# A change to a kernel

A Trainium2 kernel in raw Bass. Each change is traced through the code before it is run; then its result is given, and at the end why.

## The inputs

From the reference program:

~~~python
D_MODEL = 1024
BATCH = 1
SEQ = 256
DEPTH = 2
N_A_LAYERS = DEPTH // 2
N_B_LAYERS = DEPTH - N_A_LAYERS
N_DENSE_LAYERS = (DEPTH + 1) // 2
N_MOE_LAYERS = DEPTH // 2
A_HEADS = 8
A_HEAD_DIM = D_MODEL // A_HEADS
A_WIDTH = A_HEADS * A_HEAD_DIM
A_CHUNK = 32
B_HEADS = 16
B_KV_HEADS = 4
B_GROUP = B_HEADS // B_KV_HEADS
B_HEAD_DIM = D_MODEL // B_HEADS
CMP_BLOCK = 32
CMP_STRIDE = 16
CMP_HIDDEN = 256
SEL_BLOCK = 32
N_SELECT = 8
WINDOW = 512
Q_BLOCK = 64
N_BRANCH = 3
D_FF = 2816
N_EXPERTS = 8
TOP_K = 2
D_FF_EXPERT = 3584
NORM_EPS = 1e-6
SEL_BIG = 1e9
TINY = 1e-30
kernel_name = "yoco_hgrn2_nsa_moe_trunk"
_drawn_inputs = setup_inputs
def setup_inputs(seed: int = 0) -> dict:
    key = jax.random.key(seed)
    ks = jax.random.split(key, 25)
    dh = B_HEAD_DIM
    kv_cols = 6 * B_KV_HEADS * dh
    nsa_cols = B_HEADS * dh + N_BRANCH * B_HEADS
    return {
        "x": _normal(ks[0], (BATCH, SEQ, D_MODEL), 1.0),
        "norm_mix": 1.0 + _normal(ks[1], (DEPTH, D_MODEL), 0.02),
        "norm_ffn": 1.0 + _normal(ks[2], (DEPTH, D_MODEL), 0.02),
        "hgrn_w_in": _normal(ks[3], (N_A_LAYERS, D_MODEL, 4 * A_WIDTH), D_MODEL ** -0.5),
        "hgrn_w_out": _normal(ks[4], (N_A_LAYERS, A_WIDTH, D_MODEL), A_WIDTH ** -0.5),
        "hgrn_g_norm": 1.0 + _normal(ks[5], (N_A_LAYERS, A_HEAD_DIM), 0.02),
        "hgrn_lb_logits": _normal(ks[6], (N_A_LAYERS, A_WIDTH), 0.5),
        "kv_norm": 1.0 + _normal(ks[7], (D_MODEL,), 0.02),
        "kv_w": _normal(ks[8], (D_MODEL, kv_cols), D_MODEL ** -0.5),
        "cmp_pos_k": _normal(ks[9], (CMP_BLOCK, dh), 0.1),
        "cmp_w1_k": _normal(ks[10], (CMP_BLOCK * dh, CMP_HIDDEN), (CMP_BLOCK * dh) ** -0.5),
        "cmp_w2_k": _normal(ks[11], (CMP_HIDDEN, dh), CMP_HIDDEN ** -0.5),
        "cmp_pos_v": _normal(ks[12], (CMP_BLOCK, dh), 0.1),
        "cmp_w1_v": _normal(ks[13], (CMP_BLOCK * dh, CMP_HIDDEN), (CMP_BLOCK * dh) ** -0.5),
        "cmp_w2_v": _normal(ks[14], (CMP_HIDDEN, dh), CMP_HIDDEN ** -0.5),
        "k_norm": 1.0 + _normal(ks[15], (N_BRANCH, dh), 0.02),
        "nsa_w_in": _normal(ks[16], (N_B_LAYERS, D_MODEL, nsa_cols), D_MODEL ** -0.5),
        "nsa_w_out": _normal(ks[17], (N_B_LAYERS, B_HEADS * dh, D_MODEL), (B_HEADS * dh) ** -0.5),
        "nsa_q_norm": 1.0 + _normal(ks[18], (N_B_LAYERS, dh), 0.02),
        "ffn_w_gu": _normal(ks[19], (N_DENSE_LAYERS, D_MODEL, 2 * D_FF), D_MODEL ** -0.5),
        "ffn_w_down": _normal(ks[20], (N_DENSE_LAYERS, D_FF, D_MODEL), D_FF ** -0.5),
        "moe_router": _normal(ks[21], (N_MOE_LAYERS, D_MODEL, N_EXPERTS), D_MODEL ** -0.5),
        "moe_w_gu": _normal(ks[22], (N_MOE_LAYERS, N_EXPERTS, D_MODEL, 2 * D_FF_EXPERT), D_MODEL ** -0.5),
        "moe_w_down": _normal(ks[23], (N_MOE_LAYERS, N_EXPERTS, D_FF_EXPERT, D_MODEL), D_FF_EXPERT ** -0.5),
    }
def setup_inputs(seed=0):
    import zlib
    import numpy as np
    out = dict(_drawn_inputs(seed))
    spreads = {}
    factors = {'hgrn_g_norm': 3.165,
     'kv_norm': 5.166,
     'cmp_pos_k': 5.886,
     'k_norm': 4.073,
     'nsa_q_norm': 8.0,
     'cmp_pos_v': 7.895}
    for name, (base, spread) in spreads.items():
        noise = np.random.default_rng([zlib.crc32(name.encode()), seed]).standard_normal(out[name].shape)
        drawn = base * np.exp(spread * noise) if base else spread * noise
        out[name] = __import__('jax').numpy.asarray(drawn.astype(out[name].dtype))
    for name, factor in factors.items():
        out[name] = (out[name] * factor).astype(out[name].dtype)
    return out
~~~

## The kernel

This version passes the check below. Parts that the changes do not touch are left out, as marked.

~~~python
from contextlib import ExitStack
import concourse.bass as bass
import numpy as np
from concourse import mybir
F32 = mybir.dt.float32
F32R = mybir.dt.float32r
BF16 = mybir.dt.bfloat16
U8 = mybir.dt.uint8
I32 = mybir.dt.int32
ALU = mybir.AluOpType
ACT = mybir.ActivationFunctionType
AX = mybir.AxisListType
P = 128
T, D = 256, 1024
TB, KD = T // P, D // P
NH_A, DH_A = 8, 128
NH, NG, GRP, DH = 16, 4, 4, 64
DA = DH + 2
FF, FFE, NE = 2816, 3584, 8
CB, CS, NCMP, CH = 32, 16, 15, 256
EPS, TINY, NEG = 1e-6, 1e-30, -1e30
SLOTS = 7
ARENA = 16384
ITEM = 4096
N_HGRN_IN, N_HGRN_OUT, N_GU, N_DOWN, N_KV, N_CMP, N_Q, N_OUT = 8, 2, 11, 6, 3, 2, 2, 2
I_HOUT = N_HGRN_IN
I_GU = I_HOUT + N_HGRN_OUT
I_DOWN = I_GU + N_GU
I_KV = I_DOWN + N_DOWN
I_CMP = I_KV + N_KV
# ... lines 31 to 37 stand in the diff
N_PLACE = ((6, 0), (6, 2), (0, 0), (0, 2), (1, 0), (1, 2), (6, 0))
N_PLACE_FREE = (2, 2, 4, 4, 6, 6, 4)
KV_BANK = (4, 5, 6, 7, 0, 1)
KT_BANK = (6, 7, 0, 1)
Q_BANK = (0, 1, 6, 7)
QT_BANK = ((4, 5), (2, 3), (4, 5), (4, 5))
UNITS = 12
OUT_BANK = (0, 1, 4, 5)
DOWN_BANK = (6, 7, 2, 3)
GROUPS = (3, 2, 3, 3, 3, 3, 4, 2)
RANK = (0, 6, 2, 3, 4, 5, 1, 7)
LAST = NE - 1
BEFORE = tuple(sum(GROUPS[:p]) for p in range(NE + 1))
CAPS = tuple(32 * g for g in GROUPS)
BASE = tuple(32 * g for g in BEFORE[:NE])
MAIN = 32 * BEFORE[NE]
SPILL_G = 3
SPILL_Y = (6, 7, 0)
# ... lines 56 to 68 stand in the diff
C_CMASK = C_KPOS + TB * 2
C_CPOS = C_CMASK + TB * 32
C_TIE = C_CPOS + 2
C_HALF = C_TIE + 64
C_EKEY = C_HALF + 8
C_TBL = C_EKEY + NE
C_ONE = C_TBL + 4 * NE
C_ALL = C_ONE + 1
LEVELS = [0, 1, 2, 4, 8, 16, 32, 64, 128]
MLEV = 8
G_MIX0, G_MIX1, G_FFN0, G_FFN1, G_KV, G_HG = 0, 8, 16, 24, 32, 40
R_GAIN = 41
G_ROWS = 48
GQ, GK = 0, 1
def constants():
# ... lines 84 to 105 left out
    for q in range(NE):
# ... lines 107 to 109 left out
        f[:, C_TBL + 2 * NE + q] = MAIN + SPILL * q - CAPS[q] - BASE[q]
# ... lines 111 to 119 left out
class Steps:
    def __init__(self, eng, sem):
        self.eng, self.sem, self.n, self.loop = eng, sem, 0, None
    def __call__(self, ins):
        self.n += 1
        ins.then_inc(self.sem, 1)
        self.eng.wait_ge(self.sem, self.n if self.loop is None else self.loop + self.n)
def trunk(nc, x, norm_mix, norm_ffn, hgrn_w_in, hgrn_w_out, hgrn_g_norm, kv_norm, kv_w,
# ... lines 128 to 130 left out
    with ExitStack() as ctx:
        def sb(name, shape, dt=F32):
            return ctx.enter_context(nc.sbuf_tensor(name, shape, dt))
        def sem(name):
            return ctx.enter_context(nc.semaphore(name))
        at0 = -(-nc.sbuf_base // 32) * 32
        ring = sb("ring", [P, SLOTS, ITEM])
        h = sb("h", [P, TB, D])
        at_xs = -(-nc.sbuf_base // 32) * 32
        xs = sb("xs", [P, TB, D])
# ... lines 141 to 151 left out
        bank = ctx.enter_context(nc.psum_tensor("bank", [P, 8, 512], F32))
        class Area:
            def __init__(self, at=0):
                self.at = at
            def __call__(self, *dims):
                n = int(np.prod(dims))
                v = arena[:, self.at:self.at + n]
                self.at += n
                assert self.at <= ARENA, self.at
                if len(dims) == 1:
                    return v
                names = "abcd"[:len(dims)]
                kw = {names[i]: dims[i] for i in range(1, len(dims))}
# ... lines 165 to 179 stand in the diff
        f_whi = [over(f"f_whi{n}", [P, QUART], at_arena + 4 * (ARENA - (n + 1) * QUART)) for n in range(F_PARTS)]
        assert 4 * N_GU * T + 2048 + F_PARTS * QUART <= ARENA
        n_arena = [over(f"n_arena{n}", [P, QUART], at_arena + 4 * at) for n, at in enumerate((5632, 6656, 9600, 10624))]
        n_xhi, n_xlo = over("n_xhi", [P, KD, T], at_arena), over("n_xlo", [P, KD, T], at_arena + 4 * 2048)
        q_xhi = ring_lo[6][:, 2 * QUART:4 * QUART].rearrange("p (k t) -> p k t", k=KD)
        q_xlo = ring_lo[0][:, 0:2 * QUART].rearrange("p (k t) -> p k t", k=KD)
        ident = cf[:, C_ID:C_ID + P]
        A = Area()
        a_q, a_k, a_c = A(NH_A, T), A(NH_A, T), A(NH_A, T)
        a_x, a_ql, a_kl = A(NH_A, T), A(NH_A, T), A(NH_A, T)
        a_st = A(2, TB, 4, P)
        a_v = A(TB, D)
        a_so = xT[:, 0:4, :].rearrange("p k t -> p (k t)").rearrange("p (g j t) -> p g j t", g=2, j=4)
        a_sg = ring[:, 5, 0:TB * D].rearrange("p (b n) -> p b n", b=TB)
# ... lines 194 to 206 left out
        b_cS = arena[:, A.at:A.at + 4 * P].rearrange("p (j t) -> p j t", j=4)
        b_cin = A(TB * D)[:, 0:CB * NG * NCMP].rearrange("p (j g c) -> p j g c", g=NG, c=NCMP)
        b_gate = A(TB, 48)
        U = A.at
# ... lines 211 to 243 left out
        assert A.at <= 6144
# ... lines 245 to 248 left out
        m_got = arena[:, 6144:8192].rearrange("p (j d) -> p j d", j=2), A(2, D)
# ... lines 250 to 255 left out
        x_rows = nc.dram_tensor("x_rows", [MAIN + NE * SPILL, D], F32, kind="Internal").ap()
        y_rows, z_rows = (nc.dram_tensor(name, [zero + 1, D], F32, kind="Internal").ap()
                          for name, zero in zip(("y_rows", "z_rows"), ZEROS))
        slot_full = [sem(f"slot_full{s}") for s in range(SLOTS)]
        q_used, q_hi, q_lo, f_x_ok, f_h_ok = (sem(n) for n in ("q_used", "q_hi", "q_lo", "f_x_ok", "f_h_ok"))
        x_in, const_in, gain_in, misc_in, wr_in = (sem(n) for n in ("x_in", "const_in", "gain_in", "misc_in", "wr_in"))
        gains_ps, gains_ok = sem("gains_ps"), sem("gains_ok")
        h_ready = sem("h_ready")
        ss_ready, rs_ready, xs_ready = sem("ss_ready"), sem("rs_ready"), sem("xs_ready")
        xT_ps, xT_dve, xT_act = sem("xT_ps"), sem("xT_dve"), sem("xT_act")
        proj_ready, f_logged, f_taken, key_ok, qv_taken = (
            sem(n) for n in ("proj_ready", "f_logged", "f_taken", "key_ok", "qv_taken"))
        dist_ready, fac_ready, ops_ready, pair_ps, pair_taken, zeroed = (
            sem(n) for n in ("dist_ready", "fac_ready", "ops_ready", "pair_ps", "pair_taken", "zeroed"))
        o_ps, osq_ready, oss_ready, ors_ready, on_ready, oT_ps, oT_act = (
            sem(n) for n in ("o_ps", "osq_ready", "oss_ready", "ors_ready", "on_ready", "oT_ps", "oT_act"))
        sg_ready, res_ps, oT_lo = sem("sg_ready"), sem("res_ps"), sem("oT_lo")
        v_hi, v_lo = sem("v_hi"), sem("v_lo")
        gu_ps, sl_ready, hm_ready, hT_ps, hT_ready = (
            sem(n) for n in ("gu_ps", "sl_ready", "hm_ready", "hT_ps", "hT_ready"))
        n3_ps, n3_dve, n3_act = (sem(n) for n in ("n3_ps", "n3_dve", "n3_act"))
        kv_ps, kv_sq, kv_ss, kv_rs, kv_norm_ok, kv_raw = (
            sem(n) for n in ("kv_ps", "kv_sq", "kv_ss", "kv_rs", "kv_norm_ok", "kv_raw"))
        kT_ps, kT_ready, cT_ps, cT_ready, cin_ready, hid_ps, hs_ready, hsT_ps, hid_ready, kvc_ps, kvc_ready = (
            sem(n) for n in ("kT_ps", "kT_ready", "cT_ps", "cT_ready", "cin_ready", "hid_ps", "hs_ready", "hsT_ps", "hid_ready", "kvc_ps", "kvc_ready"))
        kc_ss, kc_rs, kca_ready, kcT_ps, kcT_ready, pos_ps, pos_ready = (
            sem(n) for n in ("kc_ss", "kc_rs", "kca_ready", "kcT_ps", "kcT_ready", "pos_ps", "pos_ready"))
        gate_ps, gate_exp = sem("gate_ps"), sem("gate_exp")
        q_ps, q_sq, q_ss, q_rs, qa_ready, qT_ps, qT_ready = (
            sem(n) for n in ("q_ps", "q_sq", "q_ss", "q_rs", "qa_ready", "qT_ps", "qT_ready"))
        cs_ps, cs_shift, cs_exp, cs_taken, cp_ready, cpT_ps, cpT_ready = (
            sem(n) for n in ("cs_ps", "cs_shift", "cs_exp", "cs_taken", "cp_ready", "cpT_ps", "cpT_ready"))
        cs_out, csT_ps, heads_ps = sem("cs_out"), sem("csT_ps"), sem("heads_ps")
        s_ps, max_ready, p_ready, n_ready, pT_ps, pT_dve, pT_act, av_ps, heads_ok = (
# ... lines 290 to 304 stand in the diff
        S_SS, S_MS, S_RS = 0, 8, 16
        S_O = 32
        S_K = 96
        S_Q = 160
        S_C = 272
        S_CM = 288
        S_A = 400
        S_L = 456
        S_NEG = 450
        block = ctx.enter_context(nc.Block())
        def unit(u):
            return (0, u, None) if u < NG else (1, (u - NG) // 2, (u - NG) % 2)
        def score_banks(u):
# ... lines 318 to 323 left out
        def inverse(i, tb):
            at = S_SS + 3 * (2 * i + tb) + 2
            return small[:, at:at + 1]
        def slot(i):
            return ring[:, i % SLOTS, :]
        def halves(v, m):
            return v.rearrange("p n t -> p (n t)").rearrange("p (b w m) -> p b w m", w=2, m=m)
        def full(i):
            return 32 * (i // SLOTS + 1)
        def quarter_used(d):
            n, a = divmod(d, 4)
# ... lines 335 to 337 left out
        def quarter(d):
            s, a = (I_GU + d // 4) % SLOTS, slice(QUART * (d % 4), QUART * (d % 4) + QUART)
            return ring[:, s, a], ring_lo[s][:, a]
        def n_item(s):
            return I_KV + s // 4 if s < 4 * N_KV else I_Q + s // 4 - N_KV
        def n_quarter(s):
            i, a = n_item(s) % SLOTS, slice(QUART * (s % 4), QUART * (s % 4) + QUART)
            return ring[:, i, a], ring_lo[i][:, a]
# ... lines 346 to 359 left out
        def v_quarter(s):
            i, a = (4 + s // 4) % SLOTS, slice(QUART * (s % 4), QUART * (s % 4) + QUART)
            return ring[:, i, a], ring_lo[i][:, a], ring_lo[1 + s // 4][:, a]
        def o_quarter(s):
            i, a = 1 + s // 4, slice(QUART * (s % 4), QUART * (s % 4) + QUART)
            return ring[:, i, a], ring_lo[i][:, a], ring_lo[(6, 0)[s // 4]][:, a]
# ... lines 366 to 389 left out
        def products(p, ph):
            return 4 * BEFORE[p] + ph * GROUPS[p]
        turns = [(p, ph, g) for p in range(NE) for ph in range(5) for g in range(GROUPS[p])]
# ... lines 393 to 395 left out
        def bank_free(*turn):
            p, ph, g = turns[turns.index(turn) - 8]
            if ph == "P turned":
                return PT_ready, 1
            if ph == 4:
                return y_ready, BEFORE[p] + g + 1
            c, up = PHASES[ph]
            return (e_h if up else e_sl), 2 * BEFORE[p] + c * GROUPS[p] + g + 1
        def phase_of(s):
            ph = max(q for q in range(6) if FIRST[q] <= s)
            return ph, s - FIRST[ph]
        def ends_phase(s):
            return s + 1 in FIRST[1:5] or s + 1 == N_PART
        def part_used(n):
            p, s = divmod(n, N_PART)
            if s + 1 == N_PART:
                return y_ps, BEFORE[p + 1]
            if ends_phase(s):
                return e_ps, products(p, phase_of(s)[0] + 1)
            return w_free, (N_PART - 5) * p + sum(not ends_phase(q) for q in range(s + 1))
        E_ALL, T_ALL, F_ALL, S_ALL = 4 * BEFORE[NE], 2 * BEFORE[NE], (N_PART - 5) * NE, BEFORE[NE]
        Y_SENT = 64 * LAST
        @block.sync
        def _(sp):
            sp.dma_start(h[:, 0, :], x[0, 0:P, :]).then_inc(x_in, 16)
            sp.dma_start(h[:, 1, :], x[0, P:T, :]).then_inc(x_in, 16)
            i = 0
            def load(parts):
                nonlocal i
                if i >= SLOTS:
                    sp.wait_ge(*left(i - SLOTS))
                for dst, src in parts:
                    sp.dma_start(dst, src).then_inc(slot_full[i % SLOTS], 16)
# ... lines 429 to 434 left out
            for part in (1, 0, 2, 3):
                for c in range(2):
                    load(columns(w, part * D + c * 512))
# ... lines 438 to 457 left out
            sp.wait_ge(zero_made, 1)
            for a in range(2):
                sp.dma_start(x_rows[0:MAIN, :].rearrange("(n p) c -> p n c", n=8)[:, :, 512 * a:512 * a + 512],
                             b_zero[0:MAIN // 8, :].unsqueeze(1).broadcast_to([MAIN // 8, 8, 512])).then_inc(rows_zero, 16)
            for rows, zero in zip((y_rows, z_rows), ZEROS):
                sp.dma_start(rows[zero:zero + 1, :].rearrange("p (a c) -> p a c", a=2),
                             b_zero[0:1, :].unsqueeze(1).broadcast_to([1, 2, 512])).then_inc(rows_zero, 16)
            for c in range(N_OUT):
                load(columns(nsa_w_out[0], c * 512))
            assert i == I_MOE
            def weights(dst, s, e):
                ph, n = phase_of(s)
                if ph < 4:
                    c, up = PHASES[ph]
                    c0 = up * FFE + COLS[c]
                    src = moe_w_gu[0, bass.ds(e, 1), :, c0:c0 + 4 * WIDE[c]].rearrange("o (p k) c -> p (o k) c", k=KD)
                    return sp.dma_start(dst[:, 0:4 * WIDE[c]], src[:, n, :])
                c = ph - 4
                src = moe_w_down[0, bass.ds(e, 1), COLS[c]:COLS[c] + P * DEEP[c], :].rearrange(
                    "o (p b) c -> p (o b) c", b=DEEP[c])
                return sp.dma_start(dst.rearrange("p (b c) -> p b c", c=D), src[:, 2 * n:2 * n + 2, :])
            sp.wait_ge(q_ps, 4)
            e = 0
            for n in range(NE * N_PART):
                p, s = divmod(n, N_PART)
                if s == 0 and p:
# ... lines 484 to 496 stand in the diff
                sp.wait_ge(y_ps, BEFORE[NE])
                for i in range(SPILLS):
                    p = i * NE // SPILLS
                    e = sp.value_load(m_exp[0:1, p:p + 1], min_val=0, max_val=NE - 1)
                    for s in range(N_PART):
                        ph, n = phase_of(s)
                        if n == 0 and 1 <= ph <= 4:
                            sp.wait_ge(e_ps, E_ALL + 4 * SPILL_G * i + SPILL_G * ph)
                        if n == 0 and ph == 5:
# ... lines 506 to 512 stand in the diff
                sp.wait_ge(sc_taken, j + 1)
                sp.dma_start(out[0, P * tb:P * tb + P, 512 * half:512 * half + 512],
                             h[:, tb, 512 * half:512 * half + 512]).then_inc(out_done, 16)
            sp.wait_ge(out_done, 64)
        @block.gpsimd
        def _(pool):
            step = Steps(pool, pool_step)
            pool.dma_start(cf[:], const_f32).then_inc(const_in, 16)
            masks = arena[:, 2048:2048 + (MLEV + 1) * P]
            pool.wait_ge(const_in, 16)
            def inverse_rms(sums, n, width, got, count, told):
                pool.wait_ge(got, count)
# ... lines 525 to 528 left out
            def norm(i):
                for tb in range(TB):
                    inverse_rms(S_SS + 3 * (2 * i + tb), 1, D, ss_ready, 2 * i + tb + 1, rs_ready)
# ... lines 532 to 552 left out
            pool.memset(b_zero, 0.0).then_inc(zero_made, 1)
# ... lines 554 to 562 left out
            def bring(r0, G):
                for q in range(4):
                    pool.dma_start(m_x[32 * q:32 * q + 32, 0:G, :], rows(x_rows, r0, G, q)).then_inc(x_full, 16)
# ... lines 566 to 568 left out
            def put():
                for j in range(2):
                    for tb in range(TB):
                        n = TB * j + tb
                        pool.indirect_dma_start(x_rows, bass.IndirectOffsetOnAxis(m_idx[:, n:n + 1], 0),
                                                xs[:, tb, :], None).then_inc(x_put, 16)
            def brought(first, block):
                for tb in range(TB):
                    for j in range(2):
                        n = first + TB * j + tb
                        pool.indirect_dma_start(m_got[tb][:, j, :], None, block,
                                                bass.IndirectOffsetOnAxis(m_idx[:, n:n + 1], 0)).then_inc(y_got[tb], 16)
            pool.wait_ge(rows_zero, 64)
            pool.wait_ge(idx_ready, 1)
            pool.wait_ge(xs_ready, 4)
            put()
            pool.wait_ge(x_put, 64)
            for p in range(1, NE):
                if p >= 2:
                    pool.wait_ge(xt_ready, p - 1)
# ... lines 589 to 592 left out
            pool.wait_ge(idx_ready, 2)
# ... lines 594 to 596 left out
            with pool.If(most > 0):
                pool.wait_ge(xt_ready, LAST)
                step(pool.memset(m_x, 0.0))
                pool.dma_start(x_rows[MAIN:, :].rearrange("(n p) c -> p n c", p=P),
                               m_x.rearrange("p g c -> p (g c)").unsqueeze(1).broadcast_to([P, NE * SPILL // P, D])
                               ).then_inc(x_put, 16)
                pool.wait_ge(x_put, 80)
                put()
                pool.wait_ge(x_put, 144)
                for i in range(SPILLS):
                    at = slice(MAIN + 32 * SPILL_G * i, MAIN + 32 * SPILL_G * (i + 1))
                    pool.wait_ge(xt_ready, i + LAST)
                    bring(at, SPILL_G)
                    pool.wait_ge(y_ready, i * SPILL_G + (S_ALL + SPILL_G))
                    store(z_rows, slice(at.start - MAIN, at.stop - MAIN), SPILL_G)
                pool.wait_ge(y_out, Y_SENT + 64 * SPILLS)
                pool.wait_ge(sc_taken, 4)
                brought(8, z_rows)
        @block.scalar
        def _(act):
# ... lines 617 to 624 left out
            def squared(i, tb, count, junk=None):
# ... lines 626 to 629 left out
                act.activation(xs[:, tb, :] if junk is None else junk, h[:, tb, :], ACT.Square,
# ... lines 631 to 643 left out
            def weight_high(*ss):
                for s in ss:
                    i = 4 + s // 4
                    act.wait_ge(slot_full[i % SLOTS], full(i))
# ... lines 648 to 669 left out
            def out_high(s):
                i = I_HOUT + s // 4
                act.wait_ge(slot_full[i % SLOTS], full(i))
# ... lines 673 to 677 left out
            for n in range(9):
# ... lines 679 to 694 left out
                if n < 8:
                    act.wait_ge(proj_ready, 9 + n)
                    it, tb = divmod(n % 4, 2)
# ... lines 698 to 707 left out
            def o_turned(j):
                tb, grp = divmod(j, 2)
# ... lines 710 to 726 left out
            def round_to(n):
                for d in range(quarters[0], min(n, N_QUART)):
                    act.wait_ge(slot_full[(I_GU + d // 4) % SLOTS], full(I_GU + d // 4))
# ... lines 730 to 766 left out
            def weight_high(*ss):
                for s in ss:
                    i = n_item(s)
                    act.wait_ge(slot_full[i % SLOTS], full(i))
# ... lines 771 to 798 left out
            for j in range(6):
                it, tb = divmod(j, 2)
                if j == 1:
                    weight_high(6, 7)
                if j == 2:
# ... lines 804 to 808 left out
                    act.dma_start(b_wg, nsa_w_in[0, :, D:D + 48].rearrange("(k p) c -> p k c", p=P)).then_inc(wr_in, 16)
# ... lines 810 to 904 left out
            for b in range(KD):
                act.wait_ge(x_ps, b // 4 + 1)
                act.activation(m_xt[:, 0, 0:GROUPS[0], b, :],
                               bank[:, 7 - b // 4, CAPS[0] * (b % 4):CAPS[0] * (b % 4) + CAPS[0]].rearrange(
                                   "p (g t) -> p g t", t=32),
                               ACT.Copy, scale=gain[:, G_ROWS + b:G_ROWS + b + 1]).then_inc(x_act, 1)
# ... lines 911 to 913 left out
            def gated(g, b, c, made, taken):
                act.wait_ge(e_ps, made)
                act.wait_ge(e_h, taken)
                act.activation(m_sl[:, g, 0:WIDE[c]], bank[:, b, 0:WIDE[c]], ACT.Silu).then_inc(e_sl, 1)
# ... lines 918 to 921 left out
            for p in range(NE):
                G = GROUPS[p]
                for c in range(2):
# ... lines 925 to 927 left out
                    if p == LAST and c == 0:
                        act.wait_ge(PT_ps, 1)
                        act.activation(m_PT.rearrange("p g t -> p (g t)"), bank[:, bank_of(LAST, "P turned", 0), :], ACT.Copy).then_inc(PT_ready, 1)
# ... lines 931 to 934 left out
            with act.If(most > 0):
                act.wait_ge(sc_ps, 2)
                with act.Fori(0, SPILLS) as i:
                    act.activation(small[:, 506:507], cf[:, C_ONE:C_ONE + 1], ACT.Silu)
                    for c in range(2):
                        for g in range(SPILL_G):
                            gated(g, g, c, i * (4 * SPILL_G) + (E_ALL + 2 * c * SPILL_G + g + 1),
                                  i * (2 * SPILL_G) + (T_ALL + c * SPILL_G))
                    for g in range(SPILL_G):
                        result(g, SPILL_Y[g], i * SPILL_G + (BEFORE[NE] + g + 1), i * 64 + Y_SENT)
        @block.vector
        def _(dve):
# ... lines 947 to 1031 left out
            def rows_low(j):
                tb, grp = divmod(j, 2)
# ... lines 1034 to 1038 left out
            for j in range(4):
                tb, grp = divmod(j, 2)
# ... lines 1041 to 1070 left out
            def residual(first, j):
                tb, half = divmod(j, 2)
                dve.wait_ge(res_ps, first + j + 1)
                dst = h[:, tb, 512 * half:512 * half + 512]
                made = bank[:, DOWN_BANK[j] if first else j, :]
# ... lines 1076 to 1165 left out
            def key_turned(j):
                br, tb = divmod(j, 2)
# ... lines 1168 to 1299 left out
            def normalized(u):
# ... lines 1301 to 1306 left out
                if br is None:
# ... lines 1308 to 1321 left out
            def added(j):
                tb, half = divmod(j, 2)
# ... lines 1324 to 1336 left out
            dve.wait_ge(rows_zero, 64)
# ... lines 1338 to 1386 left out
                                   rs3.broadcast_to([P, TB, NE]), ALU.mult))
            mine, other = m_lg.unsqueeze(3).broadcast_to(wide4), m_lg.unsqueeze(2).broadcast_to(wide4)
            tie = cf[:, C_TIE:C_TIE + 64].rearrange("p (e j) -> p e j", e=NE).unsqueeze(1).broadcast_to(wide4)
            step(dve.tensor_tensor(m_cmp, other, mine, ALU.is_equal))
            step(dve.tensor_tensor(m_cmp, m_cmp, tie, ALU.mult))
            step(dve.tensor_tensor(m_cmp2, other, mine, ALU.is_gt))
            step(dve.tensor_tensor(m_cmp, m_cmp, m_cmp2, ALU.add))
            step(dve.tensor_reduce(m_cnt, m_cmp, AX.X, ALU.add))
            dve.tensor_scalar(sel_b[:, 0:TB * NE].rearrange("p (b e) -> p b e", b=TB), m_cnt, 2.0, None,
                              ALU.is_lt).then_inc(sel_ready, 1)
            step(dve.tensor_scalar(m_sel[:, 0:TB, :], m_cnt, 2.0, None, ALU.is_lt))
            dve.wait_ge(rank_ps, 1)
            step(dve.tensor_copy(m_ranks, bank[:, 5, 0:(TB + 1) * NE].rearrange("p (b e) -> p b e", e=NE)))
# ... lines 1400 to 1406 stand in the diff
            numbers = cf[:, C_IOTA:C_IOTA + NE]
            step(dve.scalar_tensor_tensor(m_key, m_all, float(NE), cf[:, C_EKEY:C_EKEY + NE], ALU.mult, ALU.add))
            wide8 = m_cmp2[:, 0, :, :]
            step(dve.tensor_tensor(wide8, m_key.unsqueeze(1).broadcast_to(square),
                                   m_key.unsqueeze(2).broadcast_to(square), ALU.is_gt))
            step(dve.tensor_reduce(m_at, wide8, AX.X, ALU.add))
            step(dve.tensor_tensor(m_Q, m_at.unsqueeze(2).broadcast_to(square),
                                   cf[:, C_TBL + 3 * NE:C_TBL + 4 * NE].unsqueeze(1).broadcast_to(square), ALU.is_equal))
            tables = cf[:, C_TBL:C_TBL + 3 * NE].rearrange("p (n q) -> p n q", n=3)
            step(dve.tensor_tensor(m_tab3, m_Q.unsqueeze(1).broadcast_to(cube),
                                   tables.unsqueeze(2).broadcast_to(cube), ALU.mult))
            step(dve.tensor_reduce(m_tab, m_tab3, AX.X, ALU.add))
            base, cap, jump = (m_tab[:, n, :].unsqueeze(1).broadcast_to(pair) for n in range(3))
# ... lines 1420 to 1425 left out
            dve.tensor_copy(m_idx[:, 0:4], m_pick.rearrange("p j b -> p (j b)")).then_inc(idx_ready, 1)
# ... lines 1427 to 1448 left out
            for n, kept, first in ((1, m_good, 0), (2, m_ov, MAIN)):
                zero = float(ZEROS[n - 1])
                step(dve.scalar_tensor_tensor(m_to, m_pick, -(zero + first), kept, ALU.add, ALU.mult))
# ... lines 1452 to 1455 left out
            last.then_inc(idx_ready, 1)
            dve.wait_ge(lg_exp, 1)
            step(dve.tensor_scalar(m_wt[:, 0, :], m_wt[:, 1, :], 1.0, None, ALU.add))
            step(dve.reciprocal(m_wt[:, 0, :], m_wt[:, 0, :]))
            step(dve.tensor_tensor(m_wt[:, 1, :], m_wt[:, 1, :], m_wt[:, 0, :], ALU.mult))
            step(dve.tensor_tensor(m_mix, m_wt, m_good, ALU.mult))
            step(dve.tensor_tensor(m_over, m_wt, m_ov, ALU.mult))
            step(dve.tensor_tensor(m_last, m_last, m_in, ALU.mult))
            step(dve.tensor_tensor(m_last, m_last, m_wt, ALU.mult))
            step(dve.tensor_tensor(m_w7, m_last[:, 0, :], m_last[:, 1, :], ALU.add))
            for tb in range(TB):
                last = dve.tensor_scalar(m_PW[:, tb, :, :, :],
# ... lines 1468 to 1474 stand in the diff
            def turned_rows(w, G, came):
                dve.wait_ge(x_full, came)
                step(dve.transpose(m_xt[:, w, 0:G, :, :], m_x[:, 0:G, :].rearrange("p g (a b) -> p g b a", b=KD)))
                dve.tensor_tensor(m_xt[:, w, 0:G, :, :], m_xt[:, w, 0:G, :, :],
                                  gain[:, G_ROWS:G_ROWS + KD].unsqueeze(1).unsqueeze(3).broadcast_to([P, G, KD, 32]),
                                  ALU.mult).then_inc(xt_ready, 1)
            def hidden(g, w, b, c, made, gate, turned, done):
                dve.wait_ge(e_ps, made)
                dve.wait_ge(e_sl, gate)
                if turned is not None:
                    dve.wait_ge(e_t, turned)
                dve.tensor_tensor(m_h[:, w, 0:WIDE[c]], m_sl[:, g, 0:WIDE[c]], bank[:, b, 0:WIDE[c]],
# ... lines 1487 to 1489 left out
                dve.transpose(m_t[c][:, g, :, :],
                              m_h[:, w, 0:WIDE[c]].rearrange("p (a b) -> p b a", b=DEEP[c])).then_inc(e_t, 1)
            for p in range(NE):
                G = GROUPS[p]
                for c in range(2):
                    for g in range(G):
                        n = products(p, 2 * c + 1) + g
                        at = 2 * BEFORE[p] + c * G + g
                        hidden(g, at % 2, bank_of(p, 2 * c + 1, g), c, n + 1, at + 1, at - 1 if at >= 2 else None,
# ... lines 1499 to 1510 left out
            for tb in range(TB):
                dve.wait_ge(sc_ps, tb + 1)
                for half in range(2):
                    dst = h[:, tb, 512 * half:512 * half + 512].rearrange("p (j c) -> p j c", j=2)
                    dve.tensor_tensor(dst, dst, bank[:, 4 * tb + 2 * half:4 * tb + 2 * half + 2, 0:256],
                                      ALU.add).then_inc(sc_taken, 1)
            dve.wait_ge(route_ready, 2)
            most = dve.value_load(flag[0:1, 0:1], min_val=0, max_val=T)
            with dve.If(most > 0):
                before = step.n
                with dve.Fori(0, SPILLS) as i:
                    step.n, step.loop = 0, i + before
                    dve.wait_ge(e_ps, i * (4 * SPILL_G) + E_ALL)
                    turned_rows(0, SPILL_G, i * 64 + (64 * NE))
                    for c in range(2):
                        for g in range(SPILL_G):
                            at = T_ALL + c * SPILL_G + g
                            hidden(g, at % 2, SPILL_G + g, c,
                                   i * (4 * SPILL_G) + (E_ALL + (2 * c + 1) * SPILL_G + g + 1),
                                   i * (2 * SPILL_G) + (at + 1), i * (2 * SPILL_G) + (at - 1),
                                   i * SPILL_G + BEFORE[NE])
                step.n, step.loop = before + SPILLS, None
# ... lines 1533 to 1538 left out
        def _(pe):
# ... lines 1540 to 1553 left out
            def arrived(i):
                pe.wait_ge(slot_full[i % SLOTS], full(i))
# ... lines 1556 to 1597 left out
            for n in range(9):
                if n < 8:
                    it, tb = divmod(n, 2)
# ... lines 1601 to 1619 left out
            def recurrent_out(j):
                tb, grp = divmod(j, 2)
# ... lines 1622 to 1629 left out
            def out_hgrn(j, a, kinds):
                tb, c = divmod(j, 2)
# ... lines 1632 to 1697 left out
            def down_quarter(f):
                wh, wl = parts(4 * N_GU + f, D)
                order = [(kind, tb, c) for kind in range(3) for tb in range(TB) for c in range(2)]
                if f == 2 * N_GU - 1:
                    order.sort(key=lambda at: at[1])
# ... lines 1703 to 1750 left out
            def shared(j):
                it, tb = divmod(j, 2)
# ... lines 1753 to 1857 left out
            def scores(u, js):
                tb, g, br = unit(u)
                dst = score_banks(u)
                for j in js:
                    if j % 2 == 0 and br is None:
                        mm(dst[:, j // 2, :], cb[:, 0:P], cb[:, 2 * P:3 * P].unsqueeze(1).broadcast_to([P, 4, P]),
                           start=True, stop=False)
                    if j % 2 == 0 and br is not None:
# ... lines 1866 to 1868 left out
                    k = b_kT[0:DA, 0:2, g, 0:P] if br is None else b_kT[0:DA, br, g, :]
# ... lines 1870 to 1880 left out
            def attend(u):
# ... lines 1882 to 1885 left out
                for x in range(2):
                    for par in range(2):
                        dst = heads_bank(g)[DH * par:DH * par + DH, :]
                        pT = b_pT[:, u % 2, :, :].rearrange("p (j a x) t -> p x a j t", j=2, a=2)[:, x, par, :, :]
                        v = b_v[:, x, 0, DH * g:DH * g + DH] if br is None else b_v[:, br, x, DH * g:DH * g + DH]
# ... lines 1891 to 1909 left out
            def out_half(j, ks=range(KD)):
                tb, c = divmod(j, 2)
# ... lines 1912 to 2014 left out
            pe.wait_ge(n3_act, 2)
            router(1, 0, 4)
            pe.wait_ge(h_ready, 12)
            turn_rows(1, 1, 4, 2)
            turn_rows(1, 2, 6, 2)
            pe.wait_ge(n3_dve, 2)
            router(1, 4, 2)
            pe.wait_ge(n3_dve, 3)
            router(1, 6, 2)
            pe.wait_ge(sel_ready, 1)
            tri, ones = cb[:, 3 * P:4 * P], cb[:, 4 * P:4 * P + 1].broadcast_to([P, P])
            mm(bank[:, 5, 0:24], tri, sel_b[:, :], start=True, stop=False)
# ... lines 2027 to 2033 stand in the diff
                              xs[:, tb, :].rearrange("p (a b) -> p b a", b=KD)[:, b, :], m_P[:, tb, :],
                              start=tb == 0, stop=tb == 1)
                if b % 4 == 3:
                    last.then_inc(x_ps, 1)
            def block_product(b, g, k, w, c, x):
                for j in range(4):
                    last = mm(bank[32 * j:32 * j + 32, b, 0:WIDE[c]], m_xt[:, x, g, k, :],
                              w[:, WIDE[c] * j:WIDE[c] * j + WIDE[c]], start=k == 0, stop=k == KD - 1)
                return last
            def row_product(y, g, b, w, c):
                for j in range(4):
# ... lines 2045 to 2059 stand in the diff
                        last = block_product(bank_of(p, ph, g), g, k, w, c, p % 2)
                        if k == KD - 1:
                            last.then_inc(e_ps, 1)
                    if k < KD - 1:
                        last.then_inc(w_free, 1)
# ... lines 2065 to 2071 stand in the diff
                                pe.wait_ge(*bank_free(p, 4, g))
                            if b == 0:
                                pe.wait_ge(e_t, 2 * BEFORE[p] + c * G + g + 1)
                            last = row_product(bank_of(p, 4, g), g, b, w, c)
                            if c and b == DEEP[1] - 1:
                                last.then_inc(y_ps, 1)
                    if not (c and i == parts - 1):
                        last.then_inc(w_free, 1)
            for p in range(NE):
                if p:
# ... lines 2082 to 2088 stand in the diff
                            last = tp(bank[:, bank_of(LAST, "P turned", 0), T * g + P * tb:T * g + P * tb + P],
                                      m_PW[:, tb, g, :, :].rearrange("p j t -> p (j t)"), ident)
                    last.then_inc(PT_ps, 1)
                wide(p, 1)
                wide(p, 2)
                wide(p, 3)
                down(p, 0)
                down(p, 1)
            pe.wait_ge(e_h, T_ALL)
            pe.wait_ge(y_ready, S_ALL)
            for tb in range(TB):
                for g in range(2):
                    for j in range(4):
# ... lines 2102 to 2104 left out
                last.then_inc(sc_ps, 1)
            pe.wait_ge(route_ready, 2)
            most = pe.value_load(flag[0:1, 0:1], min_val=0, max_val=T)
            with pe.If(most > 0):
                pe.wait_ge(sc_taken, 4)
                with pe.Fori(0, SPILLS) as i:
                    pe.wait_ge(xt_ready, i + (LAST + 1))
                    pe.wait_ge(y_ready, i * SPILL_G + S_ALL)
                    for ph, (c, up) in enumerate(PHASES):
                        pe.wait_ge(spill_full, i * (16 * N_PART) + 16 * FIRST[ph + 1])
                        if up:
                            pe.wait_ge(e_h, i * (2 * SPILL_G) + (T_ALL + c * SPILL_G))
                        else:
# ... lines 2118 to 2130 stand in the diff
                                    last.then_inc(y_ps, 1)
                        if c == 0:
                            last.then_inc(w_free, 1)
_INS = ["x", "norm_mix", "norm_ffn", "hgrn_w_in", "hgrn_w_out", "hgrn_g_norm", "kv_norm", "kv_w",
        "cmp_pos_k", "cmp_w1_k", "cmp_w2_k", "cmp_pos_v", "cmp_w1_v", "cmp_w2_v", "k_norm",
        "nsa_w_in", "nsa_w_out", "nsa_q_norm", "ffn_w_gu", "ffn_w_down", "moe_router", "moe_w_gu",
        "moe_w_down"]
def kernel(**inputs):
    import concourse.bacc as bacc
    from concourse.bass_utils import run_bass_kernel_spmd
    nc = bacc.Bacc("TRN2", target_bir_lowering=False, num_devices=1)
    arrays, args = {}, []
    for name in _INS:
# ... lines 2144 to 2148 left out
    args.append(nc.dram_tensor("out_h", (1, T, D), F32, kind="ExternalOutput").ap())
# ... lines 2150 to 2152 left out
~~~

## The check

Each version is built for the chip and then run in the instruction-level simulator with its race detector on. The run must end, and the outputs must be finite and agree with the reference within bounds. A version can fail by a data race, a semaphore race, a deadlock, NaN or inf, wrong values, a read of memory that it has not written, or a refusal by the build. The simulator fills memory that was never written with NaN and refuses most reads of bytes that still belong to an earlier tile.

## Change 1, to the kernel above

~~~diff
--- before.py
+++ after.py
@@ -31,7 +31,7 @@
 I_Q = I_CMP + N_CMP
 I_OUT = I_Q + N_Q
 I_MOE = I_OUT + N_OUT
-HALF, RAWS = ITEM // 2, 14
+HALF, RAWS, CHUNK = ITEM // 2, 18, 512
 QUART, F_PARTS = ITEM // 4, 3
 N_QUART = 4 * N_GU + FF // P
 N_VG = 17
@@ -56,13 +56,16 @@
 SPILL = T - min(CAPS)
 SPILLS = NE * SPILL // (32 * SPILL_G)
 ZEROS = (BASE[LAST], NE * SPILL)
-WIDE = (512, 384)
+WIDE = (384, 512)
 COLS = (0, 4 * WIDE[0])
 DEEP = (WIDE[0] // 32, WIDE[1] // 32)
 PHASES = ((0, 0), (0, 1), (1, 0), (1, 1))
-FIRST = (0, 8, 16, 24, 32, 40)
+FIRST = (0, 8, 16, 24, 32, 38)
 N_PART = 46
-assert 4 * sum(WIDE) == FFE and SPILL % (32 * SPILL_G) == 0
+SIZES = tuple(4 * WIDE[0] // CHUNK if q < 16 else 4 for q in range(N_PART))
+AROUND = SLOTS * ITEM // CHUNK
+TURN = sum(SIZES)
+assert 4 * sum(WIDE) == FFE and SPILL % (32 * SPILL_G) == 0 and TURN % AROUND == 0
 C_ID, C_IOTA, C_TRI = 0, 128, 256
 C_QPOS = 384
 C_KPOS = C_QPOS + TB * NH * 2
@@ -165,15 +168,21 @@
                 return v.rearrange(f"p ({' '.join(names)}) -> p {' '.join(names)}", **kw)
         def over(name, shape, at):
             return nc.alloc_sbuf_tensor_at(name, shape, F32R, offset=at)
-        def raw(r):
-            at = (ITEM + r * HALF) % (SLOTS * ITEM)
-            return ring[:, at // ITEM, at % ITEM:at % ITEM + HALF]
-        def raw_full(r):
-            return half_full[r // 2] if r % 2 else slot_full[(r // 2 + 1) % SLOTS]
-        def part_here(n):
-            r = n % RAWS
-            before = 0 if r % 2 else 2 * len(range((r // 2 + 1) % SLOTS, I_MOE, SLOTS))
-            return raw_full(r), 16 * (before + n // RAWS + 1)
+        def spill_part(r):
+            return ring[:, 1 + r // 2, HALF * (r % 2):HALF * (r % 2) + HALF]
+        def chunks(n):
+            p, q = divmod(n, N_PART)
+            first = TURN * p + sum(SIZES[:q])
+            return first, first + SIZES[q]
+        def ring_part(n):
+            first, last = (CHUNK * c + ITEM for c in chunks(n))
+            at = first % (SLOTS * ITEM)
+            assert at + last - first <= SLOTS * ITEM
+            return ring[:].rearrange("p s n -> p (s n)")[:, at:at + last - first]
+        def part_before(n):
+            first, last = (c - AROUND for c in chunks(n))
+            return max((m for m in range(max(0, n - RAWS - 1), n) if chunks(m)[0] < last and first < chunks(m)[1]),
+                       default=None)
         ring_lo = [over(f"ring_lo{n}", [P, ITEM], at0 + 4 * n * ITEM) for n in range(SLOTS)]
         f_xhi, f_xlo = over("f_xhi", [P, KD, T], at_xs), over("f_xlo", [P, KD, T], at_xT)
         f_hlo, f_hhi = over("f_hlo", [P, 2 * N_GU, T], at_arena), over("f_hhi", [P, 2 * N_GU, T], at_arena + 4 * (2 * N_GU * T + 2048))
@@ -290,15 +299,16 @@
             sem(n) for n in ("s_ps", "max_ready", "p_ready", "n_ready", "pT_ps", "pT_dve", "pT_act", "av_ps", "heads_ok"))
         lg_ps, lg_shift, lg_exp, sel_ready, rank_ps, route_ready = (
             sem(n) for n in ("lg_ps", "lg_shift", "lg_exp", "sel_ready", "rank_ps", "route_ready"))
-        half_full = [sem(f"half_full{s}") for s in range(SLOTS)]
+        SIGNALS = {0: 1, 1: 2, 2: 3, 3: 4, 4: 5, 13: 6, 16: 0}
+        part_full = [slot_full[SIGNALS[r]] if r in SIGNALS else sem(f"part_full{r}") for r in range(RAWS)]
         w_free, spill_full = sem("w_free"), sem("spill_full")
-        zero_made, rows_zero, idx_ready, P_ready, x_put, x_full, x_ps, x_act, xt_ready = (
-            sem(n) for n in ("zero_made", "rows_zero", "idx_ready", "P_ready", "x_put", "x_full", "x_ps", "x_act", "xt_ready"))
+        zero_made, rows_zero, idx_ready, x_put, x_full, x_ps, x_act, xt_ready = (
+            sem(n) for n in ("zero_made", "rows_zero", "idx_ready", "x_put", "x_full", "x_ps", "x_act", "xt_ready"))
         e_ps, e_sl, e_h, e_t, y_ps, y_ready, y_out = (
             sem(n) for n in ("e_ps", "e_sl", "e_h", "e_t", "y_ps", "y_ready", "y_out"))
         y_got = [sem(f"y_got{tb}") for tb in range(TB)]
-        PW_ready, PT_ps, PT_ready, sc_ps, sc_taken = (
-            sem(n) for n in ("PW_ready", "PT_ps", "PT_ready", "sc_ps", "sc_taken"))
+        PT_ps, PT_ready, sc_ps, sc_taken = (
+            sem(n) for n in ("PT_ps", "PT_ready", "sc_ps", "sc_taken"))
         out_done = sem("out_done")
         dve_step, act_step, pool_step = sem("dve_step"), sem("act_step"), sem("pool_step")
         init_ok, masks_ok, neg_ok = sem("init_ok"), sem("masks_ok"), sem("neg_ok")
@@ -484,13 +494,13 @@
                     if p == 1:
                         sp.wait_ge(route_ready, 1)
                     e = sp.value_load(m_exp[0:1, p:p + 1], min_val=0, max_val=NE - 1)
-                if n == 10:
+                if n == 13:
                     sp.wait_ge(res_ps, 11)
-                if n == 12:
+                if n == 16:
                     sp.wait_ge(res_ps, 12)
-                if n >= RAWS:
-                    sp.wait_ge(*part_used(n - RAWS))
-                weights(raw(n % RAWS), s, e).then_inc(raw_full(n % RAWS), 16)
+                if part_before(n) is not None:
+                    sp.wait_ge(*part_used(part_before(n)))
+                weights(ring_part(n), s, e).then_inc(part_full[n % RAWS], 16)
             sp.wait_ge(route_ready, 2)
             most = sp.value_load(flag[0:1, 0:1], min_val=0, max_val=T)
             with sp.If(most > 0):
@@ -506,7 +516,7 @@
                             sp.wait_ge(w_free, F_ALL + i + 1)
                         if n == 0 and ph == 0 and i:
                             sp.wait_ge(y_ps, BEFORE[NE] + SPILL_G * i)
-                        weights(raw(n), s, e).then_inc(spill_full, 16)
+                        weights(spill_part(n), s, e).then_inc(spill_full, 16)
                 sp.wait_ge(h_ready, 13)
             for j in range(4):
                 tb, half = divmod(j, 2)
@@ -1400,7 +1410,7 @@
             for tb in range(TB):
                 last = dve.tensor_scalar(m_P[:, tb, :], cf[:, C_IOTA:C_IOTA + CAPS[0]], m_pos[:, tb, 0:1],
                                          m_sel[:, tb, 0:1], ALU.is_equal, ALU.mult)
-            last.then_inc(P_ready, 1)
+            last.then_inc(sel_ready, 1)
             for j in range(2):
                 step(dve.tensor_scalar(m_one[:, j, :, :], m_cnt, float(j), None, ALU.is_equal))
             two, square, cube, pair = [P, 2, TB, NE], [P, NE, NE], [P, 3, NE, NE], [P, TB, NE]
@@ -1468,7 +1478,7 @@
                                          cf[:, C_IOTA:C_IOTA + 64].rearrange("p (g t) -> p g t", g=2).unsqueeze(2)
                                          .broadcast_to([P, 2, 4, 32]), m_r7[:, tb:tb + 1], m_w7[:, tb:tb + 1],
                                          ALU.is_equal, ALU.mult)
-            last.then_inc(PW_ready, 1)
+            last.then_inc(sel_ready, 1)
             def mix(tb, j, weights):
                 return dve.scalar_tensor_tensor(h[:, tb, :], m_got[tb][:, j, :], weights[:, j, tb:tb + 1], h[:, tb, :],
                                                 ALU.mult, ALU.add)
@@ -2027,7 +2037,7 @@
             mm(bank[:, 5, 8:24], ones, sel_b[:, 0:NE].unsqueeze(1).broadcast_to([P, 2, NE]), start=False, stop=False)
             mm(bank[:, 5, 16:24], ones, sel_b[:, NE:2 * NE], start=False, stop=True).then_inc(rank_ps, 1)
             pe.wait_ge(xs_ready, 4)
-            pe.wait_ge(P_ready, 1)
+            pe.wait_ge(sel_ready, 2)
             for b in range(KD):
                 for tb in range(TB):
                     last = mm(bank[:, 7 - b // 4, CAPS[0] * (b % 4):CAPS[0] * (b % 4) + CAPS[0]],
@@ -2045,15 +2055,17 @@
                     last = mm(bank[32 * j:32 * j + 32, y, 0:256], m_t[c][:, g, b, :], w[:, b % 2, 256 * j:256 * j + 256],
                               start=c == 0 and b == 0, stop=c == 1 and b == DEEP[1] - 1)
                 return last
-            def part_full(n):
-                pe.wait_ge(*part_here(n))
-                return raw(n % RAWS)
+            def arrived_part(n):
+                r = n % RAWS
+                slots_before = 2 * len(range(SIGNALS[r], I_MOE, SLOTS)) if r in SIGNALS else 0
+                pe.wait_ge(part_full[r], 16 * (slots_before + n // RAWS + 1))
+                return ring_part(n)
             def wide(p, ph):
                 c, up = PHASES[ph]
                 for k in range(KD):
                     if p == 0 and ph == 0:
                         pe.wait_ge(x_act, k + 1)
-                    w = part_full(N_PART * p + FIRST[ph] + k)
+                    w = arrived_part(N_PART * p + FIRST[ph] + k)
                     for g in range(GROUPS[p]):
                         if k == 0 and turns.index((p, ph, g)) >= 8:
                             pe.wait_ge(*bank_free(p, ph, g))
@@ -2065,7 +2077,7 @@
             def down(p, c):
                 G, parts = GROUPS[p], DEEP[c] // 2
                 for i in range(parts):
-                    w = part_full(N_PART * p + FIRST[4 + c] + i).rearrange("p (b c) -> p b c", c=D)
+                    w = arrived_part(N_PART * p + FIRST[4 + c] + i).rearrange("p (b c) -> p b c", c=D)
                     for b in (2 * i, 2 * i + 1):
                         for g in range(G):
                             if b == 0 and c == 0:
@@ -2082,7 +2094,7 @@
                     pe.wait_ge(xt_ready, p)
                 wide(p, 0)
                 if p == LAST:
-                    pe.wait_ge(PW_ready, 1)
+                    pe.wait_ge(sel_ready, 3)
                     pe.wait_ge(*bank_free(LAST, "P turned", 0))
                     for g in range(2):
                         for tb in range(TB):
@@ -2118,13 +2130,13 @@
                             pe.wait_ge(e_sl, i * (2 * SPILL_G) + (T_ALL + c * SPILL_G))
                         for g in range(SPILL_G):
                             for k in range(KD):
-                                last = block_product(SPILL_G * up + g, g, k, raw(k), c, 0)
+                                last = block_product(SPILL_G * up + g, g, k, spill_part(k), c, 0)
                             last.then_inc(e_ps, 1)
                     pe.wait_ge(e_t, i * (2 * SPILL_G) + (T_ALL + 2 * SPILL_G))
                     for c in range(2):
                         pe.wait_ge(spill_full, i * (16 * N_PART) + 16 * (FIRST[5] if c == 0 else N_PART))
                         for b in range(DEEP[c]):
-                            w = raw(b // 2).rearrange("p (b c) -> p b c", c=D)
+                            w = spill_part(b // 2).rearrange("p (b c) -> p b c", c=D)
                             for g in range(SPILL_G):
                                 last = row_product(SPILL_Y[g], g, b, w, c)
                                 if c and b == DEEP[1] - 1:
~~~

### Trace

1. The hunks in order.
- Constants: `RAWS` 14 to 18, new `CHUNK` = 512.
- `WIDE` becomes (384, 512), so `COLS` = (0, 1536), `DEEP` = (12, 16), `FIRST[5]` = 38; new `SIZES`, `AROUND`, `TURN`.
- `raw`, `raw_full`, `part_here` give way to `spill_part`, `chunks`, `ring_part`, `part_before`, all on `ring`.
- `half_full` gives way to `part_full` (seven borrowed `slot_full`, eleven new); `P_ready` and `PW_ready` go.
- Sync: `res_ps` waits move to n = 13 and 16; the reuse wait uses `part_before`.
- Spill loads use `spill_part`.
- Vector: two increments move to `sel_ready`.
- Tensor: waits `sel_ready` 2 and 3, `arrived_part`, `spill_part`.

2. Constants. 4·(384+512) = 3584 = `FFE`. `SIZES` is 3 for q < 16 and 4 for the other 30, so `TURN` = 48 + 120 = 168. `AROUND` = 7·4096/512 = 56, and 168 = 3·56. The assert holds. Down parts: 6 + 8 = 14, and 32 + 6 = 38, 38 + 8 = 46, which agrees with `FIRST` and `N_PART`.

3. Does a part straddle the end of the ring? The position in chunks is (first + 8) mod 56. Parts 0 to 15 cover 8 to 56 exactly. Part 16 (first 48) starts at 0; parts 16 to 29 fill 0 to 56; part 30 (first 104) starts at 0; part 44 (first 160) starts at 0 and part 45 covers 4 to 8. Part 46 starts at 8 again. The assert in `ring_part` never fires. Shapes fit: 3 chunks = 1536 = `4 * WIDE[0]`, 4 chunks = 2048 = `4 * WIDE[1]` = two rows of `D`.

4. First lap against the attention weights. `I_GU` = 10, `I_DOWN` = 21, `I_KV` = 27, `I_CMP` = 30, `I_Q` = 32, `I_OUT` = 34, `I_MOE` = 36. The two `nsa_w_out` items sit in slots 6 and 0. Slot 6 is chunks 48 to 56. Part 12 covers 44 to 47, slot 5. Part 13 covers 47 to 50 and is the first into slot 6, behind `if n == 13: sp.wait_ge(res_ps, 11)`. Part 16 is the first into slot 0, behind `res_ps` 12. These are the old guards of raw(10) (slot 6) and raw(12) (slot 0), moved to the right parts.

5. Reuse waits. For n ≤ 15, last − 56 < 0, so none. For n = 16 and 17 the range is −8 to 0, none. n = 18: range 0 to 4, overlapping parts 0 and 1, result 1. n = 19: 4 to 8, result 2. n = 29: 44 to 48, parts 14 and 15, result 15. n = 30: part 16. n = 46: 112 to 115, part 32. n = 61: 157 to 160, part 43. n = 62: part 44. n = 64: 0 to 4 of the next position, parts 46 and 47, result 47. The result lies 14 to 18 parts back (n = 61 gives 18), inside the window of 19. The wait names the latest overlapping part. The Trainium skill, "TensorE: Matmul & The Clock Gate", states that matmuls start and end in program order, so the signal of part m covers the matmul reads of all earlier parts.

6. Two DMAs in flight on one `part_full`? Parts n and n − 18 share a semaphore. For n = 18 the wait is on part 1, later than part 0. For n = 61 it is on part 43 = n − 18 itself. In every case m ≥ n − 18, so the tensor engine has passed its wait on part n − 18 before part n is issued. The Trainium skill, "DMA: Bandwidth & Descriptors", warns against two in-flight DMAs on one semaphore; that case is excluded by `sp.wait_ge(*part_used(part_before(n)))`.

7. Borrowed counts. `slot_full[0]` holds items 0, 7, …, 35, six items, 192; part 16 waits 16·(12+1) = 208, issued after `res_ps` 12. `slot_full[6]`: five items, 160; part 13 waits 176. Slots 1 to 5: five items each; parts 0 to 4 wait 176 and follow `sp.wait_ge(q_ps, 4)`, which comes after items 32 and 33 were used. Each borrowed semaphore is bumped only after its last item was consumed.

8. Semaphore total. Seven `half_full`, `P_ready` and `PW_ready` go: −9. Eleven are added: net +2. The limit that the builder sets is not in the printed lines, and the Trainium skill does not say how many of the 256 remain for a kernel.

9. `part_used` with the new `FIRST`. `ends_phase` is true for s = 7, 15, 23, 31, 45, five parts, as `N_PART - 5` assumes. s = 37 ends `down(p, 0)`, where `if not (c and i == parts - 1)` increments `w_free`; it is counted as such. s = 45 maps to `y_ps`. Consistent. Deadlock: part n waits on a part at least 14 back, which the tensor engine consumes first.

10. `sel_ready`. All three increments come from the vector engine. The first precedes `dve.wait_ge(rank_ps, 1)`, and `rank_ps` needs `pe.wait_ge(sel_ready, 1)`, so value 1 has one source. Between the second and third stand many `step(...)` waits, and the vector queue is in order. Value 2 means `m_P` written, value 3 means `m_PW` written, matching the two tensor waits.

11. Spill parts. `spill_part(r)` is slot 1 + r//2, half r%2, for r ≤ 7: slots 1 to 4, the same bytes as old raw(r). Down counts: c = 0 waits 16·38 and reads b//2 ≤ 5; c = 1 waits 16·46 and reads b//2 ≤ 7. The last main parts are consumed before `sp.wait_ge(y_ps, BEFORE[NE])`.

12. Does the `WIDE` swap move buffers? `m_t[c]` is indexed by `DEEP[c]`, `m_sl` and `m_h` by `0:WIDE[c]`. Their definitions lie in lines 211 to 255, left out. The diff does not touch them. PSUM writes are at most 512 fp32 columns, one bank. Weight columns: c = 0 covers 0 to 1536, c = 1 covers 1536 to 3584, for gate and up alike, and the same ranges of rows for down, through `COLS`. In `row_product`, `stop` at b = `DEEP[1] - 1` = 15 is the final row.

13. `gated` and `hidden` ordering. Their waits count groups and phases and not widths, so the values are unchanged. A first product of width 384 with `start=k == 0` followed by a 512-wide group also starts with `start`, which clears the bank's bits on each quadrant written; columns 384 to 512 are written before they are read.

14. Weighing. No printed line shows a fault. The riskiest new access is the load of a 4-chunk part over two older 3-chunk parts (n = 18 to 29), closed by `sp.wait_ge(*part_used(part_before(n)))` on the later one. The open points are the two extra semaphores and the unseen shapes of `m_t`, either of which would show as a refusal at build. The forecast is a pass.

Verdict before the run: it passes the check (chance of passing: 80 in 100).

### Result

The version passed the check. It also gave the right result on a Trainium2 chip.

## Why change 1 passed

A near version failed with a semaphore race:

~~~text
SemaphoreRace: PE (I-11957) waits for semaphore $106 slot_full6 >= 160, which can be met by SP (I-177) (incremented it to 144), SP (I-178) (incremented it to 160) and also by SP (I-178) (incremented it to 160), SP (I-189) (incremented it to 176): on hardware the wait may pass after either.
~~~

From that version to this one:

~~~diff
--- before.py
+++ after.py
@@ -300,5 +300,6 @@
         lg_ps, lg_shift, lg_exp, sel_ready, rank_ps, route_ready = (
             sem(n) for n in ("lg_ps", "lg_shift", "lg_exp", "sel_ready", "rank_ps", "route_ready"))
-        part_full = slot_full + [sem(f"part_full{n}") for n in range(SLOTS, RAWS)]
+        SIGNALS = {0: 1, 1: 2, 2: 3, 3: 4, 4: 5, 13: 6, 16: 0}
+        part_full = [slot_full[SIGNALS[r]] if r in SIGNALS else sem(f"part_full{r}") for r in range(RAWS)]
         w_free, spill_full = sem("w_free"), sem("spill_full")
         zero_made, rows_zero, idx_ready, x_put, x_full, x_ps, x_act, xt_ready = (
@@ -2057,5 +2058,5 @@
             def arrived_part(n):
                 r = n % RAWS
-                slots_before = 2 * len(range(r, I_MOE, SLOTS)) if r < SLOTS else 0
+                slots_before = 2 * len(range(SIGNALS[r], I_MOE, SLOTS)) if r in SIGNALS else 0
                 pe.wait_ge(part_full[r], 16 * (slots_before + n // RAWS + 1))
                 return ring_part(n)
~~~

The exposed place is the reuse of `slot_full` as `part_full`. The two `nsa_w_out` items are 34 and 35, in slots 6 and 0, each loaded by two DMAs, and `full(34)` = 160. The first expert parts are issued behind `sp.wait_ge(q_ps, 4)` only, when those loads may still be in flight.

The near version gave part r the semaphore `slot_full[r]`, so part 6 incremented `slot_full6`. The message shows PE waiting for 160 while I-177, I-178 and I-189 give 144, 160 and 176. I-189 is part 6, since in that version part 6 is the first load on `slot_full[6]` that the sync engine issues after item 34. The count could reach 160 with one `nsa_w_out` DMA not landed. Part 0 on `slot_full[0]` against `full(35)` = 192 has the same form, though the message does not report it.

The rule comes from the message and from the Trainium skill, "DMA: Bandwidth & Descriptors": when DMAs in flight share a semaphore, a later one's increments can fill the count of an earlier one.

`SIGNALS = {0: 1, 1: 2, 2: 3, 3: 4, 4: 5, 13: 6, 16: 0}` prevents this. `slot_full[6]` goes to part 13, issued after `sp.wait_ge(res_ps, 11)`, and `slot_full[0]` to part 16, after `sp.wait_ge(res_ps, 12)`. `arrived_part` counts through the same map, giving 176 and 208. The original kernel had the same guards on `raw(10)` and `raw(12)`.

The trace in hindsight. Step 7 decided it, with step 4 placing parts 13 and 16 behind the `res_ps` waits; 160, 176, 192 and 208 recount, as do the distances of 14 to 18 in step 5. Step 14 ranked the overlapping ring load as riskiest, while the near version broke at the borrowed semaphores.

Steps 4 and 7 rested on left-out lines for what `res_ps` 11 and 12 and `q_ps` 4 signal, without saying so. Steps 8 and 12 were left open. The result settles both: the two extra semaphores fit, and `m_t`, `m_sl` and `m_h` take the swapped `WIDE`.

To carry over. When a change lends an existing DMA semaphore to a new stream of loads, check for each borrowed semaphore that the new stream's first increment is issued behind a wait showing that the old stream's last wait on it has passed, or that the increments which that wait counts have all been made. Then recount the starting value through the same mapping.
